# One hybrid layer: recurrence and attention, FFN, pooling, top-2 expert mixture

A Trainium2 kernel in Tile, and a series of changes to it. Each change is traced through the code, then its result is given.

Weights arrive as 2048-column pieces through a rotating list of load slots; `load_free` starts a load whenever the front slot's piece has been split or used. Pieces below `MOE0` are split into `hi`/`lo` halves and multiplied in three products, while expert pieces are read whole through `block`. After the mixing stage, the FFN and the banded pooling, the router takes logits from `hT`, and eight experts of seven parts each run over 64 slots, with 32 more slots under a runtime `If` and an overflow loop for larger counts. Norm scales come from `squares` into `ssq` and `finish_rs` into `rs`. Slot rings of the pools and generated semaphores order DMA, TensorE, VectorE, ScalarE and GpSimd.

## The inputs

The reference program's inputs, by name, type and shape:

~~~text
x: float32 [1, 256, 1024]
ln_mix_even: float32 [1, 1024]
w_in_even: float32 [1, 1024, 2560]
lam_q1: float32 [1, 64]
lam_k1: float32 [1, 64]
lam_q2: float32 [1, 64]
lam_k2: float32 [1, 64]
subln_g: float32 [1, 128]
conv_w: float32 [1, 4, 512]
conv_b: float32 [1, 512]
rg_wa: float32 [1, 8, 64, 64]
rg_ba: float32 [1, 8, 64]
rg_wx: float32 [1, 8, 64, 64]
rg_bx: float32 [1, 8, 64]
rg_lam: float32 [1, 512]
w_out_even: float32 [1, 1024, 1024]
ln_ffn_even: float32 [1, 1024]
ffn_wg: float32 [1, 1024, 2816]
ffn_wu: float32 [1, 1024, 2816]
ffn_wd: float32 [1, 2816, 1024]
ln_mix_odd: float32 [1, 1024]
pool_w: float32 [1, 4, 256, 256]
pool_scale: float32 [1, 1024]
ln_ffn_odd: float32 [1, 1024]
router_w: float32 [1, 1024, 8]
moe_wg: float32 [1, 8, 1024, 3584]
moe_wu: float32 [1, 8, 1024, 3584]
moe_wd: float32 [1, 8, 3584, 1024]
final_g: float32 [1024]
~~~

## The kernel

This version passes the check below. Parts that the changes do not touch are left out, as marked.

~~~python
import math
from contextlib import ExitStack
import numpy as np
import concourse.bass as bass
import concourse.tile as tile
from concourse import mybir
from concourse._compat import with_exitstack
F32 = mybir.dt.float32
F32R = mybir.dt.float32r
BF16 = mybir.dt.bfloat16
I32 = mybir.dt.int32
AF = mybir.ActivationFunctionType
OP = mybir.AluOpType
AX = mybir.AxisListType
P = 128
S = 256
D = 1024
KD = D // P
NT = S // P
W = 2048
H = 4
FFN = 2816
FC = FFN // 256
E = 8
ED = 3584
C0, C1 = 64, 32
CAP = C0 + C1
EP = ED // 512
WINDOWS = (2, 4, 8, 16)
NEG = -1.0e30
RA, RB, HB = 5, 5, 5
WARM = (8, 4, 8)
MOE0 = 10 + 4 + 3 * FC + 1
PARTS = ((0, 0), (0, 1), (1, 0))
HALLEY = math.sqrt(3 / 8)
LAM_INIT = 0.8 - 0.6 * math.exp(-0.3 * 0)
C_MASK, C_TRI, C_ONE, C_IOTA, C_ROPE, C_BAND = 0, 128, 256, 384, 512, 576
NB = 3 * 4 * P
C_END = C_BAND + NB
Q_LNE, Q_LNF, Q_LNO, Q_LNR, Q_SUB, Q_CW, Q_CB, Q_BA, Q_BX, Q_LAM = 0, 8, 16, 24, 32, 33, 49, 53, 57, 61
Q_ID = 65
Q_END = Q_ID + P
R_FG, R_PS, R_LQ = 0, D, 2 * D
R_END = 2 * D + 256
@with_exitstack
def hybrid_kernel(ctx, tc, x, cst, prm, row, gate, rtr, w_in, w_out, w_gu, w_dn, w_pool, m_gu, m_dn, out):
# ... lines 47 to 49 left out
    keep = ctx.enter_context(tc.tile_pool(name="keep", bufs=1))
    raws = ctx.enter_context(tc.tile_pool(name="raws", bufs=RA))
    halves = ctx.enter_context(tc.tile_pool(name="halves", bufs=HB))
    ps_ctx = ExitStack()
    ps = ps_ctx.enter_context(tc.tile_pool(name="ps", bufs=1, space=bass.MemoryType.PSUM))
    def bank(tag, name):
        return ps.tile([P, 512], F32, tag=tag, name=name, bufs={"acc": 4, "gu": 3, "tp": 1}[tag])
    h = keep.tile([P, NT, D], F32, name="h")
    cs = keep.tile([P, C_BAND], F32, name="cs")
    pr = keep.tile([P, Q_END], F32, name="pr")
# ... lines 60 to 62 left out
    junk = keep.tile([P, D // 2], BF16, name="junk")
    warm = keep.tile([P, 2], F32, name="warm")
# ... lines 65 to 67 left out
    def keep_warm(n, src):
        b = bank("gu", "warm")
        for _ in range(n):
            pe.matmul(b[:, 0:src.shape[-1]], src[:, 0:P], src, start=True, stop=True)
# ... lines 72 to 80 left out
    N = E * EP
# ... lines 82 to 89 left out
    class Two:
        def __init__(self):
            self.t = [halves.tile([P, W // 2], F32, tag=t_, name="two" + t_) for t_ in ("hi", "lo")]
        def tile(self, *a, **k):
            return self.t
    class Again:
        def __init__(self, t):
            self.t = t
        def tile(self, *a, **k):
            return self.t
    def more_slots(new):
        slots[:0] = [(s_, None) for s_ in new]
    def load_to(n):
        while at["load"] < min(n, len(order)):
            i = at["load"]
            r = slots.pop(0)[0]
            if hasattr(r, "tile"):
                slots.append((r, i))
                r = r.tile([P, W], F32, tag="raw", name=f"raw{i}")
# ... lines 109 to 115 left out
            at["load"] += 1
    def load_free():
        while slots[0][1] is None or slots[0][1] in used or (slots[0][1], 1) in split:
            load_to(at["load"] + 1)
            if at["load"] == len(order):
                break
    def on_pool(i, a):
        return a and i < 17
    def split_half(i, a, eng=None):
# ... lines 125 to 128 left out
        hi, lo = split[i, a] = [halves.tile([P, W // 2], F32R, tag=tag, name=f"{tag}{i}{a}") for tag in ("hi", "lo")]
# ... lines 130 to 132 left out
    def blocks(i, width):
        n = W // 2 // width
        return lambda b: [lambda u=u: split[i, b // n][u][:, b % n * width:(b % n + 1) * width] for u in range(2)]
# ... lines 136 to 146 left out
    def run_piece(products, jobs=None, when=(0, 2), eng=None, parts=4):
        i = at["piece"]
        at["piece"] += 1
        width, mms = products
        mms = mms(blocks(i, width))
        n = len(mms) // parts
        load_free()
        lead = 2 * i + 4
        run_parts([mms[q * n:(q + 1) * n] for q in range(parts)], {q: [divmod(lead + a, 2)] for a, q in enumerate(when)},
                  jobs or {}, eng)
# ... lines 157 to 171 left out
    nwt = keep.tile([P, 2, 8], F32, name="nwt")
# ... lines 173 to 182 left out
    ssq = keep.tile([P, NT, 2], F32, name="ssq")
    rs = keep.tile([P, NT], F32, name="rs")
    idb = keep.tile([P, P], BF16, name="idb")
    def squares(j, ts=range(NT), src=h):
        for t in ts:
            act.activation(junk, src[:, t, j * 512:(j + 1) * 512], AF.Square, scale=1.0 / 32, accum_out=ssq[:, t, j:j + 1])
    def rs_steps():
        v_ = nwt[:, 0, 0:NT]
        return [lambda: dve.scalar_tensor_tensor(v_, ssq[:, :, 0], 1e-6, ssq[:, :, 1], op0=OP.add, op1=OP.add)] + rstd_steps(rs, v_)
    def finish_rs():
        for step in rs_steps():
            step()
    def new_xt(name):
        return [keep.tile([P, KD, S], F32R, tag="x" + p, name=name + p, bufs=2) for p in "hl"]
    def transpose_pair(kk, tag="gu"):
        b = bank(tag, f"xt{kk}").rearrange("p (k s) -> p k s", k=2)
        for k2 in range(2):
            for t in range(NT):
                k = 2 * kk + k2
                pe.transpose(b[:, k2, t * P:(t + 1) * P], h[:, t, k * P:(k + 1) * P], ident)
        return b
# ... lines 204 to 217 left out
    rsr = keep.tile([P, S], F32, tag="row", name="rsr")
    def rs_row_a(p):
        rows_["dg"] = p.tile([P, NT, P], F32, tag="dg", name="dg", bufs=1)
        for t in range(NT):
            dve.tensor_scalar(rows_["dg"][:, t, :], ident, rs[:, t:t + 1], None, op0=OP.mult)
    def rs_row_b():
        b = bank("tp", "rsr")
        for t in range(NT):
            pe.matmul(b[:, t * P:(t + 1) * P], cs[:, C_ONE:C_ONE + P], rows_["dg"][:, t, :], start=True, stop=True)
        act.activation(rsr, b[:, 0:S], AF.Copy)
    load_to(2)
    rows_ = {}
    with tc.tile_pool(name="mix", bufs=1) as mx:
        load_to(3)
        lq = mx.tile([P, 256], F32, name="lq")
# ... lines 233 to 235 left out
        gw = mx.tile([P, 4, 2, P], F32, name="gw")
# ... lines 237 to 256 left out
        maskb = mx.tile([P, NT, 512], BF16, name="maskb")
        xb = mx.tile([P, 4, S + 4], F32, name="xb")
        st = mx.tile([P, 8, 4], F32, name="st")
        lam = pr[:, Q_LAM:Q_LAM + 4]
        z, y, y2, pp, nsp, psp = (st[:, i, :] for i in range(6))
        lv = mx.tile([P, 8], F32, name="lv")
        nlam = lv[:, 5:6]
        gs8 = mx.tile([P, 1], F32, name="gs8")
        def prepare_a():
            pool.memset(xb[:, :, 0:4], 0.0)
            pool.tensor_scalar(y, lam, -1.0, 0.0, op0=OP.mult, op1=OP.max)
            pool.tensor_scalar(z, lam, 0.0, None, op0=OP.max)
            pool.tensor_tensor(z, z, y, op=OP.add)
            pool.tensor_tensor(lq[:, 0:128], lq[:, 0:128], lq[:, 128:256], op=OP.mult)
# ... lines 271 to 298 left out
        def channels(b):
            return P, lambda w: [(b[:, c, :], w(KD * c + k)[u], xt[t_][:, k, :], k == 0 and i == 0, k == KD - 1 and i == 2)
                                 for c in range(2) for i, (u, t_) in enumerate(PARTS) for k in range(KD)]
        def first_channels(bs):
            return P, lambda w: [(bs[c][:, 0:S], w(2 * k + c)[u], xt[t_][:, k, :], k == 0 and i == 0, k == KD - 1 and i == 2)
                                 for k4 in range(2) for i, (u, t_) in enumerate(PARTS) for c in range(2)
                                 for k in range(4 * k4, 4 * k4 + 4)]
        def tokens(bs, a):
            return 512, lambda w: [(bs[t], xt[t_][:, 4 * a + k, t * P:(t + 1) * P], w(k)[u], 4 * a + k == 0 and i == 0,
                                    4 * a + k == KD - 1 and i == 2)
                                   for k in range(4) for i, (u, t_) in enumerate(PARTS) for t in range(NT)]
        def ch_bank(nm):
            return bank("acc", nm).rearrange("p (c s) -> p c s", c=2)
        cv = mx.tile([P, 4, S], F32, name="cv")
        qk = mx.tile([P, NT, 2, 512], F32, name="qk")
        v = mx.tile([P, NT, 512], F32, name="v")
        qkT = [mx.tile([P, H, S], F32, name=f"{n}T") for n in "qk"]
        def xb_out(ch, b):
            dve.tensor_tensor(xb[:, ch, 4:], b, rsr, op=OP.mult)
# ... lines 318 to 324 left out
        ri = mx.tile([P, 2, 4, S], F32, name="ri")
        gbank = {}
        def gates_a(g, cc):
            b = gbank[g, cc] = bank("gu", f"g{g}{cc}").rearrange("p (c s) -> p c s", c=2)
            for c in range(2):
                pe.matmul(b[:, c, :], gw[:, 2 * cc + c, g, :], cv[:, 2 * cc + c, :], start=True, stop=True)
        def gates_b(g, cc):
            b = gbank[g, cc]
            for c in range(2):
                ch = 2 * cc + c
                bi = (Q_BA, Q_BX)[g] + ch
                act.activation(ri[:, g, ch, :], b[:, c, :], AF.Sigmoid, bias=pr[:, bi:bi + 1])
        la = mx.tile([P, 4, S], F32, name="la")
        th = mx.tile([P, 4, S], F32, name="th")
        a2, rec = ri[:, 0], th
        fl = "p c s -> p (c s)"
        def lru_a():
            for ch in range(4):
                act.activation(la[:, ch, :], ri[:, 0, ch, :], AF.Exp, scale=nsp[:, ch:ch + 1])
                act.activation(th[:, ch, :], ri[:, 0, ch, :], AF.Tanh, scale=psp[:, ch:ch + 1])
            pool.tensor_tensor(cv, cv, ri[:, 1], op=OP.mult)
        def lru_b():
            act.activation(a2, la, AF.Square)
            dve.scalar_tensor_tensor(th.rearrange(fl), a2.rearrange(fl), 1.0, th.rearrange(fl), op0=OP.add, op1=OP.mult)
        def lru_c():
            act.activation(th, th, AF.Sqrt)
            dve.tensor_mul(cv, cv, th)
        def lru_d():
            for ch in range(4):
                dve.tensor_tensor_scan(rec[:, ch, :], la[:, ch, :], cv[:, ch, :], 0.0, op0=OP.mult, op1=OP.add)
        def qk_out(bs, a, t):
            act.activation(qk[:, t, a, :], bs[t], AF.Copy, scale=rs[:, t:t + 1])
        def v_out(bs, t):
            act.activation(v[:, t, :], bs[t], AF.Copy, scale=rs[:, t:t + 1])
        def rope(t, a):
            r0 = C_ROPE + t * 32
            r_ = mx.tile([P, 2, 8, 16], F32, name="rt", bufs=2)
# ... lines 362 to 375 left out
        def qkT_b(a, hp):
            (act.copy if hp else dve.tensor_copy)(qkT[a][:, 2 * hp:2 * hp + 2, :], qb[a, hp])
        ws, sb, es = {}, {}, {}
        sm = mx.tile([P, NT, 6, 8], F32, name="sm")
        nrm = mx.tile([P, 3, 8], F32, name="nrm")
        mxs, nmx, sums, rcp, rat = (sm[:, :, i, :] for i in range(5))
        GROUPS = {0: (0, 0, 4), 1: (1, 0, 2), 2: (1, 2, 2)}
        def scores_a(g):
# ... lines 384 to 386 left out
            for m in range(2):
                pe.matmul(bb[m], idb, maskb[:, t, :], start=True, stop=False)
            for i in range(hs):
                for m in range(2):
# ... lines 391 to 400 left out
        def scores_c(g):
            t, h0, hs = GROUPS[g]
            nk = (t + 1) * P
            for i in range(hs):
                e = es[t, h0 + i] = mx.tile([P, 2, S], F32, name="ex", bufs=4)
# ... lines 406 to 422 left out
        def weights_a(g):
# ... lines 424 to 426 left out
            for i in range(hs):
                for kt in range(n):
                    pe.transpose(b[:, (i * n + kt) * P:(i * n + kt + 1) * P], es[t, h0 + i][:, 0, kt * P:(kt + 1) * P], ident)
        def weights_b(g, eng):
            w_ = ws[g] = mx.tile([P, 512], F32, name=f"wT{g}")
            eng(w_, wb[g])
# ... lines 433 to 441 left out
        def values_b(t):
            for hd in range(H):
                act.activation(junk[:, 0:P], ob[t][:, hd * P:(hd + 1) * P], AF.Square,
                               accum_out=nrm[:, 0, 4 * t + hd:4 * t + hd + 1])
        def values_c():
            dve.scalar_tensor_tensor(nrm[:, 0, :], nrm[:, 0, :], 1.0 / P, nrm[:, 2, :], op0=OP.mult, op1=OP.add)
            for step in rstd_steps(nrm[:, 1, :], nrm[:, 0, :]):
                step()
        def values_d(t):
            m = nrm[:, 1, 4 * t:4 * t + 4].rearrange("p (h o) -> p h o", o=1).to_broadcast([P, H, P])
            dve.tensor_tensor(qk[:, t, 0, :].rearrange("p (h d) -> p h d", h=H), ob[t].rearrange("p (h d) -> p h d", h=H),
                              m, op=OP.mult)
        mt = new_xt("mt")
        mth, mtl = mt
        def outT_a(hp):
            b = qb[2, hp] = bank("gu", f"oT{hp}").rearrange("p (h s) -> p h s", h=2)
            for h2 in range(2):
                for t in range(NT):
                    hd = 2 * hp + h2
                    pe.transpose(b[:, h2, t * P:(t + 1) * P], qk[:, t, 0, hd * P:(hd + 1) * P], ident)
        def outT_b(hp):
            halve(mth[:, 2 * hp:2 * hp + 2, :], mtl[:, 2 * hp:2 * hp + 2, :], qb[2, hp], gs8)
        gb = xb[:, :, 4:]
        def gb_a(b, c):
            dve.tensor_tensor(gb[:, c, :], b, rsr, op=OP.mult)
            act.activation(gb[:, c, :], gb[:, c, :], AF.Gelu_apprx_tanh)
        def gb_b(c):
            dve.tensor_mul(rec[:, c, :], rec[:, c, :], gb[:, c, :])
            halve(mth[:, 4 + c, :], mtl[:, 4 + c, :], rec[:, c, :])
        F = lambda f, *a: (lambda: f(*a))
# ... lines 472 to 494 left out
        run_piece(tokens(bv, 1), {0: [F(weights_a, 0), F(scores_b, 2)],
                                  0.5: [F(scores_c, 2), F(scores_d, 1), F(weights_b, 0, dve.tensor_copy)],
                                  1: [F(scores_d, 2)]})
        late_jobs[0] = {0: [F(weights_a, 1), F(v_out, bv, 0), F(v_out, bv, 1)], 1: [F(weights_b, 1, act.copy), F(weights_a, 2)],
                        2: [F(values_a, 0), F(weights_b, 2, act.copy)], 2.5: [F(gb_b, 2)],
                        3: [F(values_b, 0), F(values_a, 1)], 3.5: [F(gb_b, 3)]}
        late_jobs[1] = {0: [F(values_b, 1), values_c], 2: [F(values_d, 0), F(values_d, 1)],
                        3: [F(outT_a, 0), F(outT_a, 1), F(outT_b, 0), F(outT_b, 1)]}
        acc, het = {}, {}
        def out_products(pc):
# ... lines 505 to 508 left out
            k0 = (4, 6, 0, 2)[pc]
            return 512, lambda w: [(acc[t, n], mt[t_][:, k0 + k, t * P:(t + 1) * P], w(2 * n + k)[u],
                                    pc == 0 and k == 0 and i == 0, pc == 3 and k == 1 and i == 2)
                                   for n in range(2) for t in range(NT) for k in range(2) for i, (u, t_) in enumerate(PARTS)]
        for pc in range(2):
            run_piece(out_products(pc), late_jobs[pc])
    late = ctx.enter_context(tc.tile_pool(name="late", bufs=1))
    rawb = ctx.enter_context(tc.tile_pool(name="rawb", bufs=RB))
    work_ctx = ExitStack()
    work = work_ctx.enter_context(tc.tile_pool(name="work", bufs=2))
    xt = new_xt("xf")
    def add_half(n, t):
        hv = h[:, t, n * 512:(n + 1) * 512]
        dve.tensor_add(hv, hv, acc[t, n])
    def norm_pair(kk, gain, dst, between=()):
        halve_pair(kk, transpose_pair(kk), dst, gain, between)
# ... lines 525 to 527 left out
    rt_ = late.tile([P, 7, NT, E], F32, name="rt_")
    lg, rank, cmb, pos, off, tmp8, sgn = (rt_[:, i] for i in range(7))
    gt = late.tile([P, 3, NT], F32, name="gt")
    cnt = late.tile([P, E], F32, name="cnt")
    most = late.tile([P, 1], I32, name="most")
    mskb = late.tile([P, NT, E], BF16, name="mskb")
    full = late.tile([P, E], I32, name="full")
    iota = cs[:, C_IOTA:C_IOTA + P]
    trib = late.tile([P, 2, P], BF16, name="trib")
    ahead = late.tile([P, NT, E, 2, E], BF16, name="ahead")
    lower = late.tile([P, NT, E, E], BF16, name="lower")
    rw = late.tile([P, KD, E], F32, name="rw")
    ba = late.tile([P, W], F32R, tag="band", name="ba").rearrange("p (b g s) -> p b g s", g=4, s=P)
    bah, bal = ba[:, 0:3], ba[:, 3]
    def load_late():
        sp.dma_start(rw, rtr)
        ps_ = late.tile([P, D], F32, tag="hl", name="ps_")
        sp.dma_start(ps_, row[:, R_PS:R_PS + D].to_broadcast([P, D]))
        rows_["ps"] = ps_.rearrange("p (a g c) -> p a g c", a=2, g=2)
        bn = late.tile([P, NB], F32, tag="hh", name="bn")
        sp.dma_start(bn, cst[:, C_BAND:C_END])
        rows_["band"] = bn.rearrange("p (b g s) -> p b g s", g=4, s=P)
    def bands():
        for i in range(3):
            pool.tensor_copy(bah[:, i], rows_["band"][:, i])
        pool.tensor_tensor(bal, rows_["band"][:, 0], bah[:, 0].bitcast(F32), op=OP.subtract)
        pool.tensor_copy(trib, cs[:, C_TRI:C_TRI + 2 * P].rearrange("p (a s) -> p a s", a=2))
        for k in range(KD):
# ... lines 556 to 560 left out
    def scale_pool(a):
        v_ = raw[MOE0 - 1][:, a * W // 2:(a + 1) * W // 2].rearrange("p (g k c) -> p g k c", g=2, k=2)
        for k in range(2):
            pool.tensor_tensor(v_[:, :, k, :], v_[:, :, k, :], rows_["ps"][:, a], op=OP.mult)
    def gate_up(bs, first):
        if first:
            return P, lambda w: [(bs[g], w(2 * k + g)[u], xt[t_][:, k, :], k == 0 and i == 0, k == KD - 1 and i == 2)
                                 for k4 in range(2) for g in range(2) for i, (u, t_) in enumerate(PARTS)
                                 for k in range(4 * k4, 4 * k4 + 4)]
        return P, lambda w: [(bs[g], w(KD * g + k)[u], xt[t_][:, k, :], k == 0 and i == 0, k == KD - 1 and i == 2)
                             for g in range(2) for i, (u, t_) in enumerate(PARTS) for k in range(KD)]
    def down(c):
        ht = het.pop(c)
        if c == 0:
            for n in range(2):
                for t in range(NT):
                    acc[t, n] = bank("acc", f"dn{t}{n}")
        return 512, lambda w: [(acc[t, n], ht[t_][:, k, t * P:(t + 1) * P], w(2 * n + k)[u], c == 0 and k == 0 and i == 0,
                                c == FC - 1 and k == 1 and i == 2)
                               for n in range(2) for t in range(NT) for k in range(2) for i, (u, t_) in enumerate(PARTS)]
    def hidden(j, bs, eng=pool):
        c, k = divmod(j, 2)
        if k == 0:
            het[c] = [work.tile([P, 2, S], F32R, name=n, bufs=2) for n in ("heth", "hetl")]
        th_, tl_ = het[c]
        gu = work.tile([P, 2, S], F32, name="gu_", bufs=1)
        sg = work.tile([P, S], F32, name="sg", bufs=1)
        he = work.tile([P, S], F32, name="he", bufs=1)
# ... lines 589 to 593 left out
        eng.tensor_tensor(tl_[:, k, :], he, th_[:, k, :].bitcast(F32), op=OP.subtract)
    more_slots([rawb] * RB)
    add_half(1, 0)
    add_half(1, 1)
    first = [[bank("acc", f"gu{j}{g}")[:, 0:S] for g in range(2)] for j in range(2)]
    run_two([gate_up(bs, True) for bs in first],
            {0: [load_late], 1: [F(norm_pair, 2, lnf, xt), F(norm_pair, 3, lnf, xt)], 1.5: [F(squares, 0)], 2.5: [F(squares, 1)],
             3.5: [finish_rs, F(rs_row_a, work)]})
    for j in range(2, 2 * FC):
        b = bank("gu", f"gu{j}")
# ... lines 604 to 616 left out
        if j == 2 * FC - 1:
            more_slots([Again(keep.tile([P, W], F32, tag="xl", name="spare", bufs=2))])
        if j % 2:
            run_piece(down(j // 2 - 1), {0: [F(hidden, j, bs, dve)]} if j == 2 * FC - 1 else None)
    xp = new_xt("xp")
    lno = pr[:, Q_LNO:Q_LNO + 8]
    steps = rs_steps()
    run_piece(down(FC - 1), {1.5: [F(add_half, 0, 0)], 2: [F(squares, 0, (0,))], 2.5: [F(add_half, 0, 1)],
                             3: [F(squares, 0, (1,)), F(add_half, 1, 0), F(squares, 1, (0,))]}, (0,), pool)
    tb = [transpose_pair(kk) for kk in range(2)]
    add_half(1, 1)
    tb += [transpose_pair(2), transpose_pair(3, "tp")]
    halve_pair(0, tb[0], xp, lno)
    halve_pair(1, tb[1], xp, lno)
    squares(1, (1,))
    halve_pair(2, tb[2], xp, lno, steps)
    for step in steps:
        step()
    work_ctx.close()
    work = ctx.enter_context(tc.tile_pool(name="experts", bufs=2))
    hh, hl = (late.tile([P, NT, D], F32R, tag=t_, name=t_) for t_ in ("hh", "hl"))
    pz, pd = {}, {}
    for n in range(2):
        for t in range(NT):
            pz[t, n] = bank("acc", f"pw{t}{n}")
    pool_products = 256, lambda w: [(pz[t, n][:, g2 * 256:(g2 + 1) * 256], xp[t_][:, 4 * n + 2 * g2 + k2, t * P:(t + 1) * P],
                                     w(4 * n + 2 * g2 + k2)[u], k2 == 0 and i == 0, k2 == 1 and i == 2)
                                    for n in range(2) for t in range(NT) for g2 in range(2)
                                    for i, (u, t_) in enumerate(PARTS[::2] + PARTS[1:2]) for k2 in range(2)]
    def mixed_out(t, n):
        ns = slice(n * 512, (n + 1) * 512)
        halve(hh[:, t, ns], hl[:, t, ns], pz[t, n], rs[:, t:t + 1])
    def band(t, n):
        b = pd[t, n] = bank("acc", f"pd{t}{n}")
        for g2 in range(2):
            g = 2 * n + g2
            gs = slice(g * 256, (g + 1) * 256)
            if t == 0:
                terms = ((bah[:, 0, g, :], hh[:, 0, gs]), (bah[:, 0, g, :], hl[:, 0, gs]), (bal[:, g, :], hh[:, 0, gs]))
            else:
                terms = ((bah[:, 1, g, :], hh[:, 0, gs]), (bah[:, 1, g, :], hl[:, 0, gs]),
                         (bah[:, 2, g, :], hh[:, 1, gs]), (bah[:, 2, g, :], hl[:, 1, gs]))
            for i, (l, r) in enumerate(terms):
                pe.matmul(b[:, g2 * 256:(g2 + 1) * 256], l, r, start=i == 0, stop=i == len(terms) - 1)
    def band_out(t, n):
        hv = h[:, t, n * 512:(n + 1) * 512]
        dve.tensor_add(hv, hv, pd[t, n])
    run_piece(pool_products, {0: [F(halve_pair, 3, tb[3], xp, lno)], 1.5: [F(mixed_out, 0, 0)],
                              2.5: [F(mixed_out, 1, 0)], 3.5: [F(mixed_out, 0, 1)]}, eng=pool)
    hT = keep.tile([P, KD, S], F32, tag="xh", name="hT", bufs=2)
    mixed_out(1, 1)
    def logits(b):
        for t in range(NT):
            for k in range(KD):
                pe.matmul(b[:, t * E:(t + 1) * E], hT[:, k, t * P:(t + 1) * P], rw[:, k, :], start=k == 0, stop=k == KD - 1)
    ones = cs[:, C_ONE:C_ONE + P].bitcast(BF16)
    for n in range(2):
        for t in range(NT):
            band(t, n)
    load_free()
    more_slots([Two() for _ in range(HB)])
    more_slots([Again(late.tile([P, W], F32, tag="hl", name="sparehl"))])
    more_slots([Again(keep.tile([P, W], F32, tag="x" + t_, name="spare" + t_, bufs=2)) for t_ in "lh"])
    load_free()
    for t in range(NT):
        band_out(t, 0)
    squares(0)
    tb = [transpose_pair(kk) for kk in range(2)]
    act.copy(hT[:, 0:2, :], tb[0])
    for t in range(NT):
        band_out(t, 1)
    dve.tensor_copy(hT[:, 2:4, :], tb[1])
    tb = [transpose_pair(kk) for kk in range(2, 4)]
    act.copy(hT[:, 4:6, :], tb[0])
    dve.tensor_copy(hT[:, 6:8, :], tb[1])
    squares(1)
    finish_rs()
    lgb = bank("tp", "lg")
    logits(lgb)
    more_slots([Again(keep.tile([P, W], F32, tag="xh", name="spare3", bufs=2))])
    load_free()
    keep_warm(WARM[0], ones)
    dve.tensor_copy(lg, lgb[:, 0:NT * E].rearrange("p (t e) -> p t e", t=NT))
    other, own = (lg.rearrange("p t (a b) -> p t a b", **{n: 1}).to_broadcast([P, NT, E, E]) for n in "ab")
    dve.tensor_tensor(ahead[:, :, :, 0, :], other, own, op=OP.is_equal)
    dve.tensor_tensor(ahead[:, :, :, 1, :], other, own, op=OP.is_gt)
    dve.tensor_tensor(ahead[:, :, :, 0, :], ahead[:, :, :, 0, :], lower, op=OP.mult)
    dve.tensor_reduce(rank, ahead, axis=AX.XY, op=OP.add)
    dve.tensor_scalar(mskb, rank, 1.5, None, op0=OP.is_lt)
    pp_ = bank("acc", "pos")
    pe.matmul(pp_[:, 0:E], trib[:, 0, :], mskb[:, 0, :], start=True, stop=True)
    pe.matmul(pp_[:, E:2 * E], trib[:, 1, :], mskb[:, 0, :], start=True, stop=False)
    pe.matmul(pp_[:, E:2 * E], trib[:, 0, :], mskb[:, 1, :], start=False, stop=True)
    for t in range(NT):
        pe.matmul(pp_[:, 2 * E:3 * E], trib[:, 1, :], mskb[:, t, :], start=t == 0, stop=t == NT - 1)
    keep_warm(WARM[1], ones)
    dve.tensor_scalar(off, mskb, 512.0, -512.0, op0=OP.mult, op1=OP.add)
    def slot_scalars_a():
        dve.tensor_scalar(sgn, rank, 0.0, 2.0, op0=OP.is_equal, op1=OP.mult)
        dve.tensor_sub(sgn, sgn, mskb)
        dve.tensor_mul(tmp8, sgn, lg)
        dve.tensor_reduce(gt[:, 0], tmp8, axis=AX.X, op=OP.add)
        dve.tensor_mul(gt[:, 0], gt[:, 0], rs)
    def slot_scalars_b():
        act.activation(gt[:, 1], gt[:, 0], AF.Tanh, scale=0.5)
        for t in range(NT):
            dve.scalar_tensor_tensor(cmb[:, t, :], sgn[:, t, :], gt[:, 1, t:t + 1], mskb[:, t, :], op0=OP.mult, op1=OP.add)
        dve.tensor_scalar(cmb, cmb, 0.5, None, op0=OP.mult)
    dve.tensor_add(pos, off, pp_[:, 0:2 * E].rearrange("p (t e) -> p t e", t=NT))
    dve.tensor_copy(cnt, pp_[:, 2 * E:3 * E])
    ps_ctx.close()
    ps2 = ctx.enter_context(tc.tile_pool(name="ps2", bufs=1, space=bass.MemoryType.PSUM))
    def bank2(tag, name, bufs=1):
        return ps2.tile([P, 512], F32, tag=tag, name=name, bufs=bufs)
    def misc(name):
        return bank2("misc", name, 2)
    lnr = pr[:, Q_LNR:Q_LNR + 8]
    xe, het, y_ = {}, {}, {}
    yt = late.tile([P, W], F32, tag="band", name="yt")
    ysb, selT = yt[:, 0:1024].rearrange("p (a c) -> p a c", a=2), yt[:, 1024:1536].rearrange("p (a s) -> p a s", a=2)
    selr = late.tile([P, NT, P], F32, name="selr")
    selg = yt[:, 1536:2048].rearrange("p (t m s) -> p t m s", t=NT, m=2)
    go, yo = bank2("go", "go"), bank2("yo", "yo")
    act.activation(go[:, 0:2 * P], iota.rearrange("p (o s) -> p o s", o=1).to_broadcast([P, 2, P]), AF.Copy, scale=0.0)
    act.activation(yo, iota.rearrange("p (o s) -> p o s", o=1).to_broadcast([P, 4, P]), AF.Copy, scale=0.0)
    def counted():
        dve.tensor_reduce(tmp8[:, 0, 0:1], cnt, axis=AX.X, op=OP.max)
        dve.tensor_copy(most, tmp8[:, 0, 0:1])
        dve.tensor_copy(gt[:, 2], rs)
        dve.tensor_scalar(full, cnt, C0 + 0.5, None, op0=OP.is_gt)
    def gather_a(e):
        for t in range(NT):
            dve.tensor_scalar(selr[:, t, 0:CAP], iota[:, 0:CAP], pos[:, t, e:e + 1], rs[:, t:t + 1], op0=OP.is_equal, op1=OP.mult)
    def gates(e):
        for t in range(NT):
            for m, (a, c) in enumerate(((0, C0), (C0, C1))):
                dve.tensor_scalar(selg[:, t, m].rearrange("p (o s) -> p o s", s=c),
                                  iota[:, a:a + c].rearrange("p (o s) -> p o s", o=1).to_broadcast([P, P // c, c]),
                                  pos[:, t, e:e + 1], cmb[:, t, e:e + 1], op0=OP.is_equal, op1=OP.mult)
    def gather_b(s_, k4):
        b, n = misc("xe"), s_.shape[-1]
        v_ = b[:, 0:4 * n].rearrange("p (k s) -> p k s", k=4)
        for k in range(4):
            for t in range(NT):
                pe.matmul(v_[:, k], h[:, t, (4 * k4 + k) * P:(4 * k4 + k + 1) * P], s_[:, t, :], start=t == 0, stop=t == NT - 1)
        return v_
    def gather_c(x_, k4, b):
        n = b.shape[-1]
        dve.tensor_tensor(x_[:, 4 * k4:4 * k4 + 4, :], b,
                          lnr[:, 4 * k4:4 * k4 + 4].rearrange("p (k o) -> p k o", o=1).to_broadcast([P, 4, n]), op=OP.mult)
    gates_of = lambda b: b.rearrange("p (r g c) -> p r g c", g=2, c=P)
    def block(i, j, n=512):
        r = raw[i]
        return r[j // 1024][:, j % 1024:j % 1024 + n] if isinstance(r, list) else r[:, j:j + n]
    def gate_up_main(n, b, k):
        x_ = xe[n // EP % 2]
        for c in range(2):
            pe.matmul(b[c * C0:(c + 1) * C0], x_[:, k, 0:C0], block(MOE[n] + k // 2, (k % 2 * 2 + c) * 512), start=k == 0, stop=k == 1)
    big = {}
    def gate_up_more(n):
        x_ = xe[n // EP % 2]
        for k in range(KD):
            for c in range(2):
                for r in range(2):
                    q = (2 * c + r) * C1
                    pe.matmul(go[q:q + C1, 0:2 * P], x_[:, k, C0:CAP], block(MOE[n] + k // 2, (k % 2 * 2 + c) * 512 + r * 2 * P, 2 * P),
                              start=k == 0, stop=k == KD - 1)
    def more(parts):
        for e in sorted({n // EP for _, n in parts}):
            with tc.If(big[e] > 0, preferred_fallthrough_block=True) as c:
                for f, n in parts:
                    if n // EP == e:
                        f(n)
            with c.Else():
                pe.matmul(go[0:C1, 511:512], idb[:, 0:C1], idb[:, 0:1], start=True, stop=True)
    def hidden_a(n, b):
        sg = work.tile([P, 3, P], F32, name="sg", bufs=2)
        for v_, g_ in ((sg[:, 0:2], gates_of(b)), (sg[:, 2:3], gates_of(go[:, 0:2 * P]))):
            act.activation(v_, g_[:, :, 0, :], AF.Silu)
            dve.tensor_tensor(v_, v_, g_[:, :, 1, :], op=OP.mult)
        return sg
    def hidden_b(n, sg):
        b = bank2("tp", "tp")
        for i in range(3):
            pe.transpose(b[:, i * P:(i + 1) * P], sg[:, i, :], ident)
        het[n] = work.tile([P, 3, P], F32, name="het", bufs=2)
        act.copy(het[n].rearrange("p a c -> p (a c)"), b[:, 0:3 * P])
    def down_main(n, c):
        e, p = divmod(n, EP)
        if p == 0 and c == 0:
            y_[e] = bank2("y", "y")
        for r in range(2):
            for j in range(2):
                pe.matmul(y_[e][j * C0:(j + 1) * C0], het[n][:, r, c * C0:(c + 1) * C0], block(DOWN[n] + c, (2 * j + r) * 512),
                          start=p == c == r == 0, stop=p == EP - 1 and c == r == 1)
    def down_more(n):
        e, p = divmod(n, EP)
        for r in range(2):
            for j in range(2):
                for c in range(2):
                    q = (2 * j + c) * C1
                    pe.matmul(yo[q:q + C1], het[n][:, 2, (2 * c + r) * C1:(2 * c + r + 1) * C1], block(DOWN[n] + c, (2 * j + r) * 512),
                              start=p == r == 0, stop=p == EP - 1 and r == 1)
    def results(e):
        dve.tensor_copy(ysb[:, 1], yo)
        act.copy(ysb[:, 0], y_[e])
    def scatter_a():
        b = misc("st")
        for t in range(NT):
            for m in range(2):
                pe.transpose(b[:, m * S + t * P:m * S + (t + 1) * P], selg[:, t, m], ident)
        dve.tensor_copy(selT.rearrange("p a s -> p (a s)"), b)
    ho = {}
    def scatter_b(t, room=lambda name: misc(name)):
        bs = [room(f"sc{t}{j}") for j in range(2)]
        for m in (1, 0):
            for j in range(2):
                pe.matmul(bs[j], selT[j * C0:(j + 1) * C0, m, t * P:(t + 1) * P], ysb[j * C0:(j + 1) * C0, m], start=m == 1, stop=m == 0)
        return bs
    def scatter_c(t, bs, first=False):
        if not ho:
            ho[0] = late.tile([P, NT, D], F32, tag="hh", name="ho")
        for j in range(2):
            ns = slice(j * 512, (j + 1) * 512)
            dve.tensor_add(ho[0][:, t, ns], (h if first else ho[0])[:, t, ns], bs[j])
    MOE = [MOE0 + 6 * n - 2 * (n > 0) for n in range(N)]
    DOWN = [MOE0 + 6 * n + 8 - 4 * (n == N - 1) for n in range(N)]
    at["piece"] = MOE0
    gather_a(0)
    def load_big(e):
        big[e] = pe.value_load(full[0:1, e:e + 1], min_val=0, max_val=1)
    xe = [work.tile([P, KD, CAP], F32, name=f"xe{i}", bufs=1) for i in range(2)]
    fr = keep.tile([P, S], F32, tag="row", name="fr")
    fg = {}
    def final_gain(j):
        b = misc(f"fg{j}")
        for i in range(2):
            pe.matmul(b[:, i * S:(i + 1) * S], ident[0:4, 2 * j + i:2 * j + i + 1].to_broadcast([4, P]), fr[0:4], start=True, stop=True)
        act.copy(fg[0][:, j * 512:(j + 1) * 512], b)
    bs = [gather_b(selr[:, :, 0:CAP], k4) for k4 in range(2)]
    for k4 in range(2):
        gather_c(xe[0], k4, bs[k4])
    jobs, gb_, sc_ = {}, {}, {}
    def do(n, q, f, *a):
        jobs.setdefault((n, q), []).append(F(f, *a))
    def gather_next(e, k4):
        gb_[k4] = gather_b(selr[:, :, 0:CAP], k4)
    def gathered(e, k4):
        gather_c(xe[e % 2], k4, gb_[k4])
    def scatter_next(t):
        sc_[t] = scatter_b(t)
    def scattered(e, t):
        scatter_c(t, sc_[t], e == 0)
    def late_gains():
        fg[0] = raws.tile([P, W], F32, tag="raw", name="fg")
        for j in range(2):
            final_gain(j)
    do(0, 2, slot_scalars_a)
    do(0, 2, slot_scalars_b)
    do(0, 2, counted)
    do(0, 4, load_big, 0)
    for e in range(E):
        n = e * EP
        if e:
            do(n - 4, 2, gather_a, e)
            do(n - 3, 1, gather_next, e, 0)
            do(n - 3, 3, gathered, e, 0)
            do(n - 2, 1, gather_next, e, 1)
            do(n - 2, 3, gathered, e, 1)
            do(n, 1, load_big, e)
            do(n + 1, 1, scatter_next, 0)
            do(n + 1, 3, scattered, e - 1, 0)
            do(n + 2, 1, scatter_next, 1)
            do(n + 2, 3, scattered, e - 1, 1)
        do(n + 3, 0, gates, e)
        do(n + 4, 1, scatter_a)
    do(N - 1, 1, late_gains)
    def due(n, q):
        for f in jobs.get((n, q), ()):
            f()
    def finished(i):
        used.add(i)
        load_free()
    for n in range(N):
        b = bank2("gu", f"mg{n}", 2)
# ... lines 902 to 919 left out
        hidden_b(n, sg)
        if n == EP:
            sp.dma_start(fr[0:4], row[:, R_FG:R_FG + D].rearrange("o (j c) -> (o j) c", j=4))
    more([(down_more, N - 1)])
    for c in range(2):
        down_main(N - 1, c)
    def norm_out():
        o = raws.tile([P, W], F32, tag="raw", name="out").rearrange("p (t d) -> p t d", t=NT)
        js = [slice(j * 512, (j + 1) * 512) for j in range(2)]
        for t in range(NT):
            for j in range(2):
                squares(j, (t,), src=ho[0])
        finish_rs()
        for t in range(NT):
            for j in range(2):
                dve.scalar_tensor_tensor(o[:, t, js[j]], ho[0][:, t, js[j]], rs[:, t:t + 1], fg[0][:, js[j]], op0=OP.mult, op1=OP.mult)
                sp.dma_start(out[t * P:(t + 1) * P, js[j]], o[:, t, js[j]])
    results(E - 1)
    bs = [scatter_b(0), scatter_b(1, lambda name: bank2("gu", name, 2))]
    for t in range(NT):
        scatter_c(t, bs[t])
    norm_out()
    def whole(src):
        r = raws.tile([P, W], F32, tag="raw", name="over")
        sp.dma_start(r, src)
        return r
    def rest_of(e, r):
        s_ = selr
        x_ = rawb.tile([P, W], F32, tag="raw", name="x_")[:, 0:D].rearrange("p (k s) -> p k s", k=KD)
        y = rawb.tile([P, W], F32, tag="raw", name="y")[:, 0:D].rearrange("p (j c) -> p j c", j=2)
        dve.memset(y, 0.0)
        for t in range(NT):
            dve.tensor_scalar(s_[:, t, :], iota, pos[:, t, bass.ds(e, 1)], -float(CAP + r * P), op0=OP.subtract, op1=OP.is_equal)
            dve.tensor_scalar(selg[:, t, 0], s_[:, t, :], cmb[:, t, bass.ds(e, 1)], None, op0=OP.mult)
            dve.tensor_scalar(s_[:, t, :], s_[:, t, :], rs1[:, t:t + 1], None, op0=OP.mult)
        for k4 in range(2):
            gather_c(x_, k4, gather_b(s_, k4))
        b = misc("to")
        for t in range(NT):
            pe.transpose(b[:, t * P:(t + 1) * P], selg[:, t, 0], ident)
        dve.tensor_copy(selT[:, 0], b[:, 0:S])
        with tc.For_i(0, EP, 1) as p:
            bs = [bank2("gu", f"go{c}", 2) for c in range(2)]
            for i in range(4):
                w = whole(m_gu[(e * EP + p) * 4 + i])
                for kk in range(2):
                    for c in range(2):
                        k = 2 * i + kk
                        pe.matmul(bs[c], x_[:, k, :], w[:, (2 * kk + c) * 512:(2 * kk + c + 1) * 512], start=k == 0, stop=k == KD - 1)
            for c in range(2):
                w = whole(m_dn[(e * EP + p) * 2 + c])
                sg = work.tile([P, 3, P], F32, tag="sg", name="sgo", bufs=2)[:, 0:2]
                g_ = gates_of(bs[c])
                act.activation(sg, g_[:, :, 0, :], AF.Silu)
                dve.tensor_tensor(sg, sg, g_[:, :, 1, :], op=OP.mult)
                b = bank2("tp", "tpo")
                for i in range(2):
                    pe.transpose(b[:, i * P:(i + 1) * P], sg[:, i, :], ident)
                ht = work.tile([P, 3, P], F32, tag="het", name="hto", bufs=2)[:, 0:2]
                act.copy(ht, b[:, 0:2 * P].rearrange("p (a c) -> p a c", a=2))
                for j in range(2):
                    b = misc(f"yo{j}")
                    for k in range(2):
                        pe.matmul(b, ht[:, k, :], w[:, (2 * j + k) * 512:(2 * j + k + 1) * 512], start=k == 0, stop=k == 1)
                    dve.tensor_add(y[:, j], y[:, j], b)
        for t in range(NT):
            for j in range(2):
                b = misc(f"so{j}")
                pe.matmul(b, selT[:, 0, t * P:(t + 1) * P], y[:, j], start=True, stop=True)
                hv = ho[0][:, t, j * 512:(j + 1) * 512]
                dve.tensor_add(hv, hv, b)
    rs1 = gt[:, 2]
    many = nc.values_load(most[0:1, 0:1], min_val=0, max_val=S)
    with tc.If(many > CAP):
        with tc.For_i(0, E, 1) as e_:
            for r in range(2):
                rest_of(e_, r)
        late_gains()
        norm_out()
def constants():
    c = np.zeros((P, C_END), np.float32)
    i = np.arange(P)
    c[:, C_MASK:C_MASK + P] = np.where(i[None, :] <= i[:, None], 0.0, NEG)
    c[:, C_TRI:C_TRI + P] = i[:, None] < i[None, :]
    c[:, C_ONE:C_ONE + P] = 1.0
    c[:, C_IOTA:C_IOTA + P] = i[None, :]
    inv = np.float32(500000.0) ** (-np.arange(0, 16, 2, dtype=np.float32) / np.float32(16))
    for t in range(NT):
        ang = ((i + t * P).astype(np.float32)[:, None] * inv[None, :]).astype(np.float32)
        co, si = np.cos(ang), np.sin(ang)
        c[:, C_ROPE + 32 * t:C_ROPE + 32 * t + 32] = np.concatenate([co, co, -si, si], 1)
    src, dst = np.arange(S)[:, None], np.arange(S)[None, :]
    bands = [[], [], []]
    for w in WINDOWS:
        inside = (src <= dst) & (src > dst - w)
        a = inside / np.minimum(dst + 1, w) - (src == dst)
        for i, (r, q) in enumerate(((0, 0), (0, P), (P, P))):
            bands[i].append(a[r:r + P, q:q + P])
    c[:, C_BAND:C_END] = np.concatenate(sum(bands, []), 1)
    return c
def cols(a, n):
    return np.asarray(a).reshape(n, P).T
def rows(w, k):
    kt = w.shape[0] // P
    return w.reshape(kt // k, k, P, w.shape[1]).transpose(0, 2, 1, 3).reshape(kt // k, P, -1)
def wide_rows(w):
    return w.reshape(-1, 2, P, 2, 512).transpose(0, 2, 3, 1, 4).reshape(-1, P, W)
def channel_pairs(w):
    return w.reshape(KD, P, -1, 2, P).transpose(2, 1, 3, 0, 4).reshape(-1, P, W)
def by_row(w):
    return w.reshape(-1, P, 2, KD, P).transpose(0, 1, 3, 2, 4).reshape(-1, P, W)
# ... lines 1031 to 1060 left out
def kernel(**inputs):
    import concourse.bacc as bacc
    from concourse.bass_utils import run_bass_kernel_spmd
    nc = bacc.Bacc("TRN2", target_bir_lowering=False, num_devices=1)
    arrays, args = {}, []
    for name, a in layout(inputs).items():
        arrays[f"in_{name}"] = a
        args.append(nc.dram_tensor(f"in_{name}", a.shape, mybir.dt.from_np(a.dtype), kind="ExternalInput").ap())
    o = nc.dram_tensor("out_0", (S, D), F32, kind="ExternalOutput").ap()
    with tile.TileContext(nc) as tc:
        hybrid_kernel(tc, *args, o)
    r = run_bass_kernel_spmd(nc, [arrays], core_ids=[0])
    return np.asarray(r.results[0]["out_0"]).reshape(1, S, D)
~~~

## The check

Each version is built for the chip and then run in the instruction-level simulator with its race detector on. The run must end, and the outputs must be finite and agree with the reference within bounds. A version can fail by a data race (a PSUM bank conflict among them), a semaphore race, a deadlock, NaN or inf, wrong values, a read of memory that it has not written, or a refusal by the build. The simulator fills memory that was never written with NaN and refuses most reads of bytes that still belong to an earlier tile. Tile gives a tile its slot at its first write; tiles of one tag take their slots in the order in which the code first writes them, while other ready work may be reordered; a deadlock over slots is found when the kernel is built.

## Change 1, to the kernel above

~~~diff
--- before.py
+++ after.py
@@ -663,8 +663,12 @@
         dve.tensor_add(hv, hv, pd[t, n])
     run_piece(pool_products, {0: [F(halve_pair, 3, tb[3], xp, lno)], 1.5: [F(mixed_out, 0, 0)],
                               2.5: [F(mixed_out, 1, 0)], 3.5: [F(mixed_out, 0, 1)]}, eng=pool)
+    more_slots([Two(), Two()])
+    load_free()
     hT = keep.tile([P, KD, S], F32, tag="xh", name="hT", bufs=2)
     mixed_out(1, 1)
+    more_slots([Again(keep.tile([P, W], F32, tag="x" + t_, name="spare" + t_, bufs=2)) for t_ in "lh"])
+    load_free()
     def logits(b):
         for t in range(NT):
             for k in range(KD):
~~~

Right after the `pool_products` piece, the change adds two `Two()` pairs and a `sparel`/`spareh` pair as load slots and calls `load_free`, leaving the later additions in place. Two things are to be checked: whether the five-slot `hi`/`lo` rings of `halves` can serve every `Two()` now made, and whether the two-slot `xl`/`xh` rings can serve both spare pairs along with `hT` and `spare3`.

The diff makes two `Two()` pairs, and the kept `more_slots([Two() for _ in range(HB)])` makes five more. `load_to` puts a slot back with `slots.append((r, i))` and `Two.tile` returns the same tiles, so a pair lives until its last expert piece is read. Seven live pairs exceed five slots.

`Again` slots persist likewise. On `xl`, `spare` holds one of two slots and the first `sparel` takes the one `xp` leaves. `more_slots` prepends, so the `load_free` after the bands writes the second `sparel` and `spareh` ahead of the five pairs, and the `xl` shortage is met first.

The second `sparel` needs `spare` or the first `sparel` released, hence expert matmuls, hence the router's `logits`, which read `hT`. On `xh` both `spareh` tiles are first written before `hT`, and there are two slots, so `hT` gets none. The copies into `hT` cannot empty `xt0`, `xt1` and `xt2`, which hold all three `gu` banks, and the fourth transpose pair waits too. The circle is closed.

Verdict: it deadlocks.

Result: the version deadlocked.

~~~text
DeadlockException: Deadlock detected!
Tile xt3_3335 (needed by I-3336, InstMatmult from kernel.py::202) is waiting for a slot of tag 'gu' of pool 'ps' (bufs=3); all of that tag's slots are held by xt0_3316, xt1_3321, xt2_3330.
Tile sparel_3297 (needed by I-3299, InstDMACopy from kernel.py::114) is waiting for a slot of tag 'xl' of pool 'keep' (bufs=2); all of that tag's slots are held by spare_3049, sparel_3250.
If the tiles on a line above must be live at the same time, raise bufs= for their tag or give some of them another tag.
  line 1074, in kernel: with tile.TileContext(nc) as tc:
~~~

## Change 2, to the kernel above

~~~diff
--- before.py
+++ after.py
@@ -783,12 +783,10 @@
                               start=k == 0, stop=k == KD - 1)
     def more(parts):
         for e in sorted({n // EP for _, n in parts}):
-            with tc.If(big[e] > 0, preferred_fallthrough_block=True) as c:
+            with tc.If(big[e] > 0, preferred_fallthrough_block=True):
                 for f, n in parts:
                     if n // EP == e:
                         f(n)
-            with c.Else():
-                pe.matmul(go[0:C1, 511:512], idb[:, 0:C1], idb[:, 0:1], start=True, stop=True)
     def hidden_a(n, b):
         sg = work.tile([P, 3, P], F32, name="sg", bufs=2)
         for v_, g_ in ((sg[:, 0:2], gates_of(b)), (sg[:, 2:3], gates_of(go[:, 0:2 * P]))):
@@ -923,10 +921,10 @@
     more([(down_more, N - 1)])
     for c in range(2):
         down_main(N - 1, c)
-    def norm_out():
+    def norm_out(ts=range(NT)):
         o = raws.tile([P, W], F32, tag="raw", name="out").rearrange("p (t d) -> p t d", t=NT)
         js = [slice(j * 512, (j + 1) * 512) for j in range(2)]
-        for t in range(NT):
+        for t in ts:
             for j in range(2):
                 squares(j, (t,), src=ho[0])
         finish_rs()
@@ -994,7 +992,6 @@
         with tc.For_i(0, E, 1) as e_:
             for r in range(2):
                 rest_of(e_, r)
-        late_gains()
         norm_out()
 def constants():
     c = np.zeros((P, C_END), np.float32)
~~~

The change drops the `Else` branch in `more`, gives `norm_out` a `ts` argument for its squares loop, and drops the second `late_gains()` call. Two things are to be checked: whether `hidden_a` and `results` read written, finite `go` and `yo` when the `If` is not taken, and whether `fg[0]` keeps its `raws` slot and contents, with enough slots for `whole`, until the last `norm_out`.

Two `AF.Copy, scale=0.0` lines zero `go[:, 0:2 * P]` and all of `yo` before the expert loop. `hidden_a` reads only those columns of `go`, and `results` reads `yo`; the dropped matmul wrote `go[0:C1, 511:512]`, outside both. Sums left by an earlier expert are finite, and for `cnt` up to 64 no `pos` matches 64 to 95, so their scatter factors are zero. That place holds, and `ts` defaults to `range(NT)`.

`raws` has five slots. `fg[0]` takes one at `do(N - 1, 1, late_gains)`. The `norm_out` inside `tc.If(many > CAP)` now reads this same tile, so it is live across `tc.For_i(0, E, 1)`. Inside, `whole` is called four times for `m_gu` and twice for `m_dn`: six `over` tiles per inner trip, so the body uses all five slots.

This loop is scheduled as one block and starts only when the five `raws` slots its body uses are free. Four can be. The fifth is released after the last `norm_out`, which follows the loop and reads the `ho[0]` it updates. Loop and `fg` wait for each other: a deadlock.

Verdict: it deadlocks.

Result: the version deadlocked.

~~~text
DeadlockException: Deadlock detected!
Tile over_8875 (needed by I-8816, BassTileLoopBlock from kernel.py::992) is waiting for a slot of tag 'raw' of pool 'raws' (bufs=5); only 1 of that tag's slots is held (by fg_8661), but this control-flow block can't start until as many are free as its body uses.
If the tiles on a line above must be live at the same time, raise bufs= for their tag or give some of them another tag.
  line 1067, in kernel: with tile.TileContext(nc) as tc:
~~~

## Change 3, to the kernel above

~~~diff
--- before.py
+++ after.py
@@ -783,12 +783,10 @@
                               start=k == 0, stop=k == KD - 1)
     def more(parts):
         for e in sorted({n // EP for _, n in parts}):
-            with tc.If(big[e] > 0, preferred_fallthrough_block=True) as c:
+            with tc.If(big[e] > 0, preferred_fallthrough_block=True):
                 for f, n in parts:
                     if n // EP == e:
                         f(n)
-            with c.Else():
-                pe.matmul(go[0:C1, 511:512], idb[:, 0:C1], idb[:, 0:1], start=True, stop=True)
     def hidden_a(n, b):
         sg = work.tile([P, 3, P], F32, name="sg", bufs=2)
         for v_, g_ in ((sg[:, 0:2], gates_of(b)), (sg[:, 2:3], gates_of(go[:, 0:2 * P]))):
~~~

The change removes the `Else` branch of `more`, whose single matmul wrote column 511 of `go`, and leaves the `If` alone. Two things are to be checked: whether everything `hidden_a` and `results` read from `go` and `yo` is written and harmless when the `If` is not taken, and whether the accumulation and synchronisation of `go` and `yo` hold on both paths without that matmul.

Two `act.activation` lines with `AF.Copy, scale=0.0` fill `go[:, 0:2 * P]` and all of `yo` with zeros. `hidden_a` reads `go[:, 0:2 * P]`; the removed matmul wrote column 511. With the `If` not taken, `go` and `yo` hold zeros or an earlier expert's finite sums. `het[n][:, 2]` is read only by `down_more`, inside the `If`. `ysb[:, 1]` meets `selT[:, 1]`: not taken means `cnt` is at most 64, so `pos` is at most 63, `selg[:, t, 1]` compares it with 64 to 95, and every factor is zero.

On the taken path `gate_up_more` opens each group with `start=k == 0` at partitions 0, 32, 64 and 96, and `down_more` with `start=p == r == 0`. The Trainium skill's page "PSUM — Partial Sum Buffer" states that such a matmul clears the bits of the quadrants it writes and that groups in different quadrants are independent. No group needs the removed matmul's clear.

One register `big[e]` steers all seven parts of an expert. The `If` is scheduled as one unit and semaphores follow tile accesses, so the reads stay ordered on both paths.

Verdict: it passes the check.

Result: the version passed the check.

## Change 4, to the kernel above

~~~diff
--- before.py
+++ after.py
@@ -621,8 +621,11 @@
     xp = new_xt("xp")
     lno = pr[:, Q_LNO:Q_LNO + 8]
     steps = rs_steps()
+    more_slots([Two()])
     run_piece(down(FC - 1), {1.5: [F(add_half, 0, 0)], 2: [F(squares, 0, (0,))], 2.5: [F(add_half, 0, 1)],
                              3: [F(squares, 0, (1,)), F(add_half, 1, 0), F(squares, 1, (0,))]}, (0,), pool)
+    more_slots([Two(), Two()])
+    load_free()
     tb = [transpose_pair(kk) for kk in range(2)]
     add_half(1, 1)
     tb += [transpose_pair(2), transpose_pair(3, "tp")]
~~~

The change adds one `Two()` load slot before the last `down` piece and two more with a `load_free` after it, keeping the later `HB` ones. Two things are to be checked: whether `split_half` tiles still needed for `pool_products` can get their `hi`/`lo` slots beside the early pairs, and whether the five-slot `halves` rings can serve every `Two()` made, including the later five.

`raw[MOE0 - 1]` makes `pool_products` piece 47 and the last `down` piece 46. Piece 45 has `lead` 94 and hands `run_parts` the halves (47, 0) and (47, 1). So when the first new pair is loaded, pieces 46 and 47 hold four of the five `hi` and `lo` slots and the pair takes the fifth. Piece 46's two slots then go to the next two pairs. The splits have their slots, and that place holds.

The kernel now makes 1 + 2 + 5 = 8 pairs. `load_to` returns each to the list with `slots.append((r, i))` and `Two.tile` gives the same tiles back, so a pair stays live until the last of its expert pieces, which run up to 383, is read. After `pool_products`, three early pairs and the first two of the later five fill the ring.

The third later pair needs a `hi` slot for one of the early expert pieces. A held pair is released only after its last, much later piece is read. The `mg` banks and `het` tiles come from two-slot rings in code order, so later parts cannot pass the blocked piece. No `hi` slot is ever released: a deadlock.

Verdict: it deadlocks.

Result: the version deadlocked.

~~~text
DeadlockException: Deadlock detected!
Tile twohi_3290 (needed by I-3306, InstDMACopy from kernel.py::114) is waiting for a slot of tag 'hi' of pool 'halves' (bufs=5); all of that tag's slots are held by twohi_3096, twohi_3132, twohi_3134, twohi_3286, twohi_3288.
If the tiles on a line above must be live at the same time, raise bufs= for their tag or give some of them another tag.
  line 1073, in kernel: with tile.TileContext(nc) as tc:
~~~

## Change 5, to the kernel above

~~~diff
--- before.py
+++ after.py
@@ -532,6 +532,7 @@
     most = late.tile([P, 1], I32, name="most")
     mskb = late.tile([P, NT, E], BF16, name="mskb")
     full = late.tile([P, E], I32, name="full")
+    sc2 = late.tile([P, NT, E, 2], F32, name="sc2")
     iota = cs[:, C_IOTA:C_IOTA + P]
     trib = late.tile([P, 2, P], BF16, name="trib")
     ahead = late.tile([P, NT, E, 2, E], BF16, name="ahead")
@@ -680,7 +681,6 @@
     load_free()
     for t in range(NT):
         band_out(t, 0)
-    squares(0)
     tb = [transpose_pair(kk) for kk in range(2)]
     act.copy(hT[:, 0:2, :], tb[0])
     for t in range(NT):
~~~

The change declares a tile `sc2` in `late` and removes the `squares(0)` call that followed `band_out(t, 0)`. Two things are to be checked: whether `ssq[:, :, 0]` holds the sums for `h` as `band_out` leaves it when the next `finish_rs` reads it, and whether `sc2` can be declared without any write or read and leave the build and the other `late` tiles unaffected.

`ssq[:, :, 0]` is filled by `squares(0, ...)`. The jobs of the last `down` piece run it for both row tiles after `add_half(0, t)`, so it holds sums of `h` as the FFN left it. Then `band_out(t, 0)` adds `pd[t, 0]` into `h[:, t, 0:512]`. The removed call stood between that add and `finish_rs()`. `squares(1)` still follows `band_out(t, 1)`. So `finish_rs` adds column 0 of the old `h` to column 1 of the new one, and `rs` fits neither.

`sc2` is 2 × 8 × 2 fp32 values, 128 bytes per partition, under a name of its own. No instruction writes or reads it, so it orders nothing, and with a name of its own it takes no slot from another `late` tile.

The choice of experts survives, since `rank` compares logits taken from `hT` without `rs`. But `gather_a` scales the expert inputs by `rs`, and `slot_scalars_a` multiplies `gt[:, 0]` by it ahead of the `Tanh`. SiLU and tanh are not linear, so the final norm cannot undo the factor, and the output has wrong values.

Verdict: it gives wrong values.

Result: the version gave wrong values.

~~~text
output 0 (1, 256, 1024): relative error 2.194e-01 (under 2e-2 is asked for); farthest at (0, 3, 987): -50.03010940551758 for -21.99704360961914
~~~

## Change 6, to the kernel above

~~~diff
--- before.py
+++ after.py
@@ -689,13 +689,12 @@
     tb = [transpose_pair(kk) for kk in range(2, 4)]
     act.copy(hT[:, 4:6, :], tb[0])
     dve.tensor_copy(hT[:, 6:8, :], tb[1])
-    squares(1)
-    finish_rs()
     lgb = bank("tp", "lg")
     logits(lgb)
     more_slots([Again(keep.tile([P, W], F32, tag="xh", name="spare3", bufs=2))])
     load_free()
     keep_warm(WARM[0], ones)
+    squares(0)
     dve.tensor_copy(lg, lgb[:, 0:NT * E].rearrange("p (t e) -> p t e", t=NT))
     other, own = (lg.rearrange("p t (a b) -> p t a b", **{n: 1}).to_broadcast([P, NT, E, E]) for n in "ab")
     dve.tensor_tensor(ahead[:, :, :, 0, :], other, own, op=OP.is_equal)
@@ -711,6 +710,7 @@
         pe.matmul(pp_[:, 2 * E:3 * E], trib[:, 1, :], mskb[:, t, :], start=t == 0, stop=t == NT - 1)
     keep_warm(WARM[1], ones)
     dve.tensor_scalar(off, mskb, 512.0, -512.0, op0=OP.mult, op1=OP.add)
+    squares(1)
     def slot_scalars_a():
         dve.tensor_scalar(sgn, rank, 0.0, 2.0, op0=OP.is_equal, op1=OP.mult)
         dve.tensor_sub(sgn, sgn, mskb)
~~~

The change removes `squares(1)` and `finish_rs()` before `logits`, then adds a second `squares(0)` after the first `keep_warm` and `squares(1)` after `off`. Two things are to be checked: whether `rs` holds the scale of `h` after `band_out` when `slot_scalars_a`, `gather_a` and `counted` read it, and whether both columns of `ssq` are complete for that `h` before anything derives `rs` from them.

`rs` is written through `rs_steps`. Before the pooling, the `steps` made by `rs_steps()` fill it with the scale of `h` after the FFN, which `mixed_out` uses. `band_out` then changes both halves of `h`. The removed `finish_rs()` was the one that recomputed `rs` from the new `h` ahead of the experts; the diff adds `squares` calls but no `finish_rs`. `slot_scalars_a` multiplies `gt[:, 0]` by the old scale, `gather_a` puts it on every row in an expert's first 96 slots, and `counted` copies it to `gt[:, 2]` for the overflow loop.

Both columns of `ssq` are in fact complete: `squares(0)` follows `band_out(t, 0)` and is repeated with the same input, and `squares(1)` now stands after `off`. Yet nothing derives `rs` from them. The next `finish_rs()` is inside `norm_out`, where `squares` with `src=ho[0]` has already overwritten both columns.

Routing compares logits taken from `hT` without `rs` and is unharmed. The expert inputs and the tanh gates carry the norm of another tensor, SiLU and tanh do not pass a factor through, and the output has wrong values.

Verdict: it gives wrong values.

Result: the version gave wrong values.

~~~text
output 0 (1, 256, 1024): relative error 1.134e+00 (under 2e-2 is asked for); farthest at (0, 75, 398): 58.4568977355957 for -56.7447624206543
~~~
